# Hybrid layer: gated convolution, pooling and memory attention with split-fp16 products

A Trainium2 kernel in Tile, and a series of changes to it. Each change is traced through the code, then its result is given.

The kernel computes one layer for 1024 prompt tokens and 64 sample tokens: gated convolution, pooling and memory-attention branches, then a normalised output projection with a residual. Operands are split into high and low fp16 parts, and `mm3` issues three matmuls per product; `pair` builds each two-by-two block product from seven `mm_op` groups that accumulate in PSUM tiles of tag `pm`. The list `stages` holds loads, operand preparation, products and evacuations, and the main loop emits loads 9 stages and preparation 3 stages ahead. Convolution taps from `conv_q` and generator jobs are emitted between the stages at the paces in `RATES`. Tile derives the semaphores and gives slots by tag: `Q`, `half`, `ws`, `raw` and others in SBUF, `pm` and `pb` in PSUM.

## The inputs

The reference program's inputs, by name, type and shape:

~~~text
x_prompt: float32 [1, 1024, 1024]
x_sample: float32 [8, 8, 1024]
state_pool: float32 [1, 8, 15, 512]
state_conv: float32 [1, 8, 30, 512]
cache_mem_k: float32 [1, 8, 256, 4, 128]
cache_mem_v: float32 [1, 8, 256, 4, 128]
mem_prompt: float32 [1, 256, 1024]
norm_pre: float32 [1, 1024]
norm_post: float32 [1, 1024]
mem_norm: float32 [1, 1024]
w_mem_kv: float32 [1, 1024, 1024]
w_in: float32 [1, 1024, 6656]
pool_w: float32 [1, 4, 128, 128]
pool_scale: float32 [1, 512]
conv_w: float32 [1, 31, 512]
conv_b: float32 [1, 512]
conv_ln_g: float32 [1, 512]
conv_ln_b: float32 [1, 512]
w_branch: float32 [1, 3, 512, 1024]
w_out: float32 [1, 1024, 1024]
~~~

## The kernel

This version passes the check below. Parts that the changes do not touch are left out, as marked.

~~~python
import concourse.bass as bass
import concourse.tile as tile
from concourse import mybir
from concourse.masks import make_identity
from concourse._compat import with_exitstack
F32 = mybir.dt.float32
F16 = mybir.dt.float16
AF = mybir.ActivationFunctionType
ALU = mybir.AluOpType
AX = mybir.AxisListType
P = 128
D = 1024
KT = D // P
S = 1024
DB = 8
DS = 8
NS = DB * DS
T = S + NS
W = 512
WT = W // P
NMEM = 256
H = 4
HD = 128
WINS = (2, 4, 8, 16)
PB = 15
CW = 31
CB = CW - 1
EPS = 1e-6
TOK = [(0, 364), (364, 364), (728, 360)]
HALF = S // 2
NQ = 20
LN_AT = 39
LDPR = (9, 3)
NWS = 7
RATES = [(1.1, 2.2), (1, 1.4), (0.9, 1), (1, 1.2), (2.3, 1.4), (1.1, 1.8), (0.8, 0.9), (1.3, 0.2), (0.8, 1)]
CONV_PINNED = 1
WAIT = "wait"
WS = 16.0
GATE0 = 7 * W
@with_exitstack
def hybrid_layer_kernel(ctx, tc, i, o):
    nc = tc.nc
    cst = ctx.enter_context(tc.tile_pool(name="cst", bufs=1))
    sb = ctx.enter_context(tc.tile_pool(name="sb", bufs=1))
    psp = ctx.enter_context(tc.tile_pool(name="psp", bufs=4, space=bass.MemoryType.PSUM))
    cnt = [0]
    def nm(p):
        cnt[0] += 1
        return f"{p}{cnt[0]}"
    def pm():
        return psp.tile([P, 512], F32, tag="pm", bufs=4, name=nm("pm"))
    def pb():
        return psp.tile([P, 512], F32, tag="pb", bufs=4, name=nm("pb"))
    def Q(shape, dt=F32):
        return sb.tile(shape, dt, tag="Q", bufs=NQ, name=nm("q"))
    def half(shape=(P, HALF), dt=F32):
        return sb.tile(list(shape), dt, tag="half", bufs=5, name=nm("h"))
    def tiny(shape, dt=F32):
        return sb.tile(shape, dt, tag="tiny", bufs=24, name=nm("t"))
    def hilo(src, hi, lo, scale=1.0, eng=None):
        nc.scalar.activation(hi, src, AF.Copy, scale=scale)
        if isinstance(scale, float) and scale == 1.0:
            (eng or nc.vector).tensor_tensor(lo, src, hi, ALU.subtract)
        else:
            nc.vector.scalar_tensor_tensor(lo, src, scale, hi, ALU.mult, ALU.subtract)
    def mm3(out, wx, start=True, stop=True, partial=False, pinned=False):
        n = len(wx)
        for j, (wh, wl, xh, xl) in enumerate(wx):
            ins = nc.tensor.matmul(out, wh, xh, start=start and j == 0, stop=False, skip_group_check=partial)
            if pinned and j == 0:
                tc.keep_in_program_order(ins)
            nc.tensor.matmul(out, wh, xl, start=False, stop=False, skip_group_check=partial)
            nc.tensor.matmul(out, wl, xh, start=False, stop=stop and j == n - 1, skip_group_check=partial)
    jobs, rest = [], []
    conv_q = []
    def job_step():
        for queue in (jobs, rest):
            for _ in range(len(queue)):
                if not queue:
                    break
                g = queue.pop(0)
                try:
                    said = next(g)
                except StopIteration:
                    continue
                queue.insert(1, g)
                if said is not WAIT:
                    return
    def drain_jobs():
        while jobs or rest:
            job_step()
    ready = {}
    def until(what, bi):
        def f():
            while ready.get((what, bi), 0) < WT:
                job_step()
        return f
    def now(what, bi, n=1):
        ready[what, bi] = ready.get((what, bi), 0) + n
    def conv_step(n):
        for _ in range(min(n, len(conv_q))):
            conv_q.pop(0)()
    ident = cst.tile([P, P], F32, name="ident")
    make_identity(nc, ident)
    ones = cst.tile([P, P], F32, name="ones")
    nc.gpsimd.memset(ones, 1.0)
    meanw = cst.tile([P, P], F32, name="meanw")
    nc.gpsimd.memset(meanw, 1.0 / W)
    eps = cst.tile([P, 1], F32, name="eps")
    nc.gpsimd.memset(eps, EPS)
    nc.scalar.activation(tiny([P, 1]), eps, AF.Sqrt)
    def newton(s, v, shape, sc=1.0):
# ... lines 113 to 116 left out
        if n == 1:
            nc.vector.scalar_tensor_tensor(t, r, v, r, ALU.mult, ALU.mult)
        else:
            nc.vector.tensor_tensor(t, r, r, ALU.mult)
            nc.vector.tensor_tensor(t, t, v, ALU.mult)
        nc.vector.tensor_scalar(t, t, -0.5, 1.5, ALU.mult, ALU.add)
        nc.vector.scalar_tensor_tensor(r, r, sc, t, ALU.mult, ALU.mult)
        return r
    def rstd_of(ss, inv_n, sc=1.0):
        p, n = ss.shape
        s = tiny([P, n])[:p]
        nc.scalar.activation(s, ss, AF.Sqrt, scale=inv_n, bias=eps[:p])
        v = tiny([P, n])[:p]
        nc.vector.tensor_scalar(v, ss, inv_n, EPS, ALU.mult, ALU.add)
        return newton(s, v, (p, n), sc)
    def load(src, rows, eng=None):
        x = Q([P, D])
        (eng or nc.sync).dma_start(out=x[:rows], in_=src)
        return x[:rows]
    def rstds(xs):
        ss = tiny([P, len(xs)])[: xs[0].shape[0]]
        for t, x in enumerate(xs):
            nc.scalar.activation(junk[: x.shape[0]], x, AF.Square, accum_out=ss[:, t : t + 1])
        return rstd_of(ss, 1.0 / D)
    BO = cst.tile([P, 7, 2, 4, HALF], F16, name="BO")
# ... lines 142 to 147 left out
    def new_ws():
        return sb.tile([P, 2, 4, P], F16, tag="ws", bufs=NWS, name=nm("ws"))
    def new_raw():
        return sb.tile([P, 4, 2 * P], F32, tag="raw", bufs=4, name=nm("raw"))
    def load_pair(kh, c0):
        raw = new_raw()
        src = i["w_in"][0, kh * HALF : (kh + 1) * HALF, c0 : c0 + 2 * P]
        nc.sync.dma_start(out=raw, in_=src.rearrange("(k p) c -> p k c", p=P))
        return raw
    FIRST = 3 * W
# ... lines 158 to 160 left out
    xs = load(i["x_sample"].rearrange("b s d -> (b s) d"), NS)
    mems = [load(i["mem_prompt"][0, t * P : (t + 1) * P, :], P) for t in range(2)]
    par = half((P, P))
    rows = [("mem_norm", 8), ("pool_scale", 4), ("conv_b", 4), ("conv_ln_g", 4), ("conv_ln_b", 4)]
    r0 = 0
    for name, n in rows:
        nc.sync.dma_start(out=par[r0 : r0 + n, :], in_=i[name].rearrange("a (r c) -> (a r) c", c=P))
        r0 += n
    cwr = half((CW * WT, P))
    nc.sync.dma_start(out=cwr, in_=i["conv_w"].rearrange("a j (r c) -> (a j r) c", c=P))
    B11, B21, B22, T1, T2, T3, T4 = range(7)
    BS = cst.tile([P, 2, KT, NS], F16, name="BS")
    g_pre = cst.tile([P, KT], F32, name="g_pre")
    def scale_x(xs, r, act):
        for t, x in enumerate(xs):
            if act:
                nc.scalar.activation(x, x, AF.Copy, scale=r[:, t : t + 1])
            else:
                nc.vector.tensor_scalar(x, x, r[:, t : t + 1], None, ALU.mult)
    def flip(k, t, bank=pb):
        p = bank()
        for c, x in enumerate(xt[4 * t : 4 * t + 4]):
            nc.tensor.transpose(p[:, c * P : (c + 1) * P], x[:, k * P : (k + 1) * P], ident)
        return p, g_pre[:, k : k + 1]
    def bo(n, k):
        return BO[:, n, 0, k, :], BO[:, n, 1, k, :]
    sg0, mem = {}, {}
    def startup():
        p = pb()
        nc.tensor.transpose(p[:, :KT], gpr, ident[:KT, :KT])
        nc.vector.tensor_copy(g_pre, p[:, :KT])
        w0 = [new_ws() for _ in range(4)]
        hx = [Q([P, 2, HALF]) for _ in range(4)]
        def first_w(j):
            hilo(raw0[j // 2][:, :, (j % 2) * P : (j % 2 + 1) * P], w0[j][:, 0], w0[j][:, 1], WS)
        r = rstds(xt[0:4])
        ps = [flip(k, 0, pb if k < 4 else pm) for k in range(KT - 1)]
        dg = half()
        for t in range(4):
            nc.vector.tensor_scalar(dg[:, t * P : (t + 1) * P], ident, r[:, t : t + 1], None, ALU.mult)
        p = pm()
        for t in range(4):
            nc.tensor.matmul(p[:, t * P : (t + 1) * P], ones, dg[:, t * P : (t + 1) * P], start=True, stop=True)
        rb = half()
        nc.scalar.activation(rb, p, AF.Copy)
        ps.append(flip(KT - 1, 0))
        first_w(0)
        rs_ = []
        for k in range(KT):
            p, gk = ps[k]
            f = hx[k % 4][:, k // 4, :]
            nc.vector.scalar_tensor_tensor(f, p, gk, rb, ALU.mult, ALU.mult)
            hilo(f, *bo(B11 if k < 4 else B21, k % 4), eng=nc.gpsimd if k % 2 else None)
            if k == 2:
                first_w(2)
            if k in (3, 7):
                rs_.append(rstds(xt[k + 1 - k // 4 * 2 : k + 3 - k // 4 * 2]))
        xs_r = rstds([xs])
        mem["r"] = rstds(mems)
        sg0.update({r: Q([P, T]) for r in range(2)})
        def first(r, t0, ops):
            p = pm()
            for kh in range(2):
                w, n = w0[2 * kh + r], ops[kh]
                mm3(p, [(w[:, 0, k, :], w[:, 1, k, :], n(k)[0], n(k)[1]) for k in range(4)], kh == 0, kh == 1)
            nc.scalar.activation(sg0[r][:, t0 : t0 + HALF], p, AF.Sigmoid, scale=1.0 / WS)
        first(0, 0, [lambda k: bo(B11, k), lambda k: bo(B21, k)])
        scale_x(xt[4:6], rs_[0], True)
        scale_x(xt[6:8], rs_[1], False)
        first_w(1)
        first_w(3)
        b12 = [Q([P, 2, 2, HALF], F16) for _ in range(2)]
        tq = [Q([P, 2, HALF]) for _ in range(4)]
        def second_half(k):
            p, gk = flip(k, 1)
            nc.vector.scalar_tensor_tensor(tq[k][:, 0], p, gk, hx[k][:, 0], ALU.mult, ALU.subtract)
            hilo(p, b12[k // 2][:, 0, k % 2], b12[k // 2][:, 1, k % 2], gk)
            p, gk = flip(k + 4, 1)
            nc.vector.scalar_tensor_tensor(tq[k][:, 1], p, gk, tq[k][:, 0], ALU.mult, ALU.subtract)
            hilo(p, *bo(B22, k), gk)
            hilo(tq[k][:, 0], *bo(T1, k), eng=nc.gpsimd)
# ... lines 242 to 250 left out
        for r in range(2):
            first(r, HALF, [lambda k: (b12[k // 2][:, 0, k % 2], b12[k // 2][:, 1, k % 2]), lambda k: bo(B22, k)])
            for k in (2 * r, 2 * r + 1):
                t3, t4 = half(), half()
# ... lines 255 to 258 left out
            if r:
                break
            nc.vector.tensor_scalar(xs, xs, xs_r, None, ALU.mult)
            p = pb()
            for k in range(KT):
                nc.tensor.transpose(p[:, k * NS : (k + 1) * NS], xs[:, k * P : (k + 1) * P], ident[:NS, :NS])
            hs_ = half()
            nc.vector.tensor_tensor(
                hs_.rearrange("p (k n) -> p k n", k=KT), p.rearrange("p (k n) -> p k n", k=KT),
                g_pre.unsqueeze(2).to_broadcast([P, KT, NS]), ALU.mult)
            hilo(hs_, BS[:, 0].rearrange("p k n -> p (k n)"), BS[:, 1].rearrange("p k n -> p (k n)"))
        p = pm()
        for r in range(2):
            for kh in range(2):
# ... lines 273 to 275 left out
    def mem_kv():
        memT = [Q([P, 2, KT // 2, NMEM], F16) for _ in range(2)]
        for t, m in enumerate(mems):
            nc.vector.tensor_scalar(m, m, mem["r"][:, t : t + 1], None, ALU.mult)
        def wload(hf, kp):
            raw = Q([P, 2, W])
            src = i["w_mem_kv"][0, kp * 2 * P : (kp + 1) * 2 * P, hf * W : (hf + 1) * W]
            nc.sync.dma_start(out=raw, in_=src.rearrange("(k p) c -> p k c", p=P))
            return raw
        yield
        for k in range(0, KT, 2):
            p = pb()
            for kk in range(2):
                for t, m in enumerate(mems):
# ... lines 290 to 297 left out
        for hf in range(2):
            pkv = [pb(), pb()]
            nxt = wload(hf, 0)
            for kp in range(4):
# ... lines 302 to 307 left out
                for kk in range(2):
                    k = 2 * kp + kk
                    for m in range(2):
                        sl = slice(m * P, (m + 1) * P)
                        mh, ml = (memT[k // 4][:, part, k % 4, sl] for part in range(2))
                        mm3(pkv[m], [(mh, ml, w[:, 0, kk], w[:, 1, kk])], start=k == 0, stop=k == KT - 1)
            kv = Q([P, 2, W])
            for m in range(2):
                nc.scalar.activation(kv[:, m, :], pkv[m], AF.Copy, scale=1.0 / WS)
            nc.sync.dma_start(out=o["mem_v" if hf else "mem_k"][0, 0].rearrange("(m p) h d -> p m (h d)", p=P), in_=kv)
            yield
            if hf:
# ... lines 320 to 322 left out
            for h in range(0, H, 2):
                p = pb()
                for a in range(2):
                    for m in range(2):
# ... lines 327 to 333 left out
    us = cst.tile([P, WT, DB, CB + DS], F32, name="us")
    es = cst.tile([P, WT, DB, PB + DS], F32, name="es")
    corr = cst.tile([P, WT, 16], F32, name="corr")
    pws = cst.tile([P, 2, WT, P], F16, name="pws")
    def states():
# ... lines 339 to 342 left out
        nc.sync.dma_start(out=stp, in_=i["state_pool"][0].rearrange("b r c -> (b r) c"))
        pwr = Q([P, WT, P])
        nc.sync.dma_start(out=pwr, in_=i["pool_w"][0].rearrange("g c d -> c g d"))
        yield
        for ch in range(WT):
            p = pb()
            for a in range(2):
                nc.tensor.transpose(p[:, a * 120 : (a + 1) * 120], stc[:, a, ch * P : (ch + 1) * P], ident[:120, :120])
            nc.scalar.activation(us[:, ch, :, :CB], p[:, :240].rearrange("p (b j) -> p b j", b=DB), AF.Copy)
            if ch % 2:
                yield
        p = pb()
        for g in range(WT):
            nc.tensor.transpose(p[:, g * 120 : (g + 1) * 120], stp[:, g * P : (g + 1) * P], ident[:120, :120])
        nc.scalar.activation(es[:, :, :, :PB], p[:, :480].rearrange("p (g b j) -> p g b j", g=WT, b=DB), AF.Copy)
        nc.gpsimd.memset(corr, 1.0)
        for g, win in enumerate(WINS):
# ... lines 360 to 367 left out
    rate = [1, 1]
    def mm_op(out, w, n, start, stop, pinned=False):
        mm3(out, [(w[:, 0, k, :], w[:, 1, k, :], BO[:, n, 0, k, :], BO[:, n, 1, k, :]) for k in range(4)], start, stop, True, pinned)
    def mm_smp(out, w, kh, start, stop):
        mm3(out, [(w[:, 0, k, :], w[:, 1, k, :], BS[:, 0, 4 * kh + k, :], BS[:, 1, 4 * kh + k, :]) for k in range(4)], start, stop)
    early = {}
    def pair(c0, dest, block, smp, sc=1.0 / WS, src=None, late=False):
        v = {}
        def ldw(kh):
            def f():
                v["raw", kh] = load_pair(kh, c0)
            return f
        def A(r, kh):
            return src(r, kh) if src else v["raw", kh][:, :, r * P : (r + 1) * P]
        def sop(name, a, b, op):
            out = sb.tile([P, 4, P], F32, tag="sr", bufs=3, name=nm("sr"))
            v[name] = [out[:, k] for k in range(4)] if src else out
            for x, y, z in zip(v[name], a, b) if src else [(out, a, b)]:
                nc.gpsimd.tensor_tensor(x, y, z, op)
        def spl(name, what):
            w = v["w", name] = new_ws()
            if src:
                for k, x in enumerate(what()):
                    hilo(x, w[:, 0, k], w[:, 1, k], 1.0)
            else:
                hilo(what(), w[:, 0], w[:, 1], WS)
        def post(dst, ps, base):
            nc.vector.scalar_tensor_tensor(dst, ps, sc, base, ALU.mult, ALU.add)
        def prep_a11():
            spl("a11", lambda: A(0, 0))
        def prep0():
            if not ahead:
                prep_a11()
            sop("s1", A(1, 0), A(1, 1), ALU.add)
            sop("s2", v["s1"], A(0, 0), ALU.subtract)
        def prep1():
            spl("s1", lambda: v["s1"])
            sop("s4", A(0, 1), v["s2"], ALU.subtract)
        def prep2():
            spl("s2", lambda: v["s2"])
            sop("s3", A(0, 0), A(1, 0), ALU.subtract)
        def prep3():
            spl("a12", lambda: A(0, 1))
        def prep4():
            spl("s3", lambda: v["s3"])
        def prep5():
            spl("a22", lambda: A(1, 1))
            if smp:
                spl("a21", lambda: A(1, 0))
        def prep6():
            spl("s4", lambda: v["s4"])
        def kept(name, ps):
            v[name] = half()
            nc.scalar.activation(v[name], ps, AF.Copy, scale=sc)
        def m0():
            v["b"] = pm()
            mm_op(v["b"], v["w", "a11"], B11, True, False)
        def e0():
            kept("p1", v["b"])
        def m1():
            v["d"] = pm()
            mm_op(v["d"], v["w", "s1"], T1, True, False)
        def m2():
            mm_op(v["b"], v["w", "s2"], T2, False, False)
        def e2():
            kept("u2", v["b"])
        def m3():
            v["a"] = pm()
            mm_op(v["a"], v["w", "a12"], B21, True, True, bool(src) and not late)
        def e3():
            c = dest(0, 0)
            post(c, v["a"], v["p1"])
            block(0, 0, c, None)
        def m4():
            mm_op(v["b"], v["w", "s3"], T3, False, False)
        def e4():
            kept("u3", v["b"])
            c = dest(1, HALF)
            post(c, v["d"], v["u3"])
            block(1, HALF, c, None)
        def m5():
            if smp:
                v["s"] = pm()
                mm_smp(v["s"][:, :NS], v["w", "a11"], 0, True, False)
                mm_smp(v["s"][:, :NS], v["w", "a12"], 1, False, True)
                mm_smp(v["s"][:, NS : 2 * NS], v["w", "a22"], 1, True, False)
                mm_smp(v["s"][:, NS : 2 * NS], v["w", "a21"], 0, False, True)
            mm_op(v["b"], v["w", "a22"], T4, False, True)
        def e5():
            for r in range(2) if smp else ():
                smp(r, v["s"][:, r * NS : (r + 1) * NS])
            block(1, 0, v["b"], sc)
        def m6():
            mm_op(v["d"], v["w", "s4"], B22, False, True)
        def e6():
            c = dest(0, HALF)
            post(c, v["d"], v["u2"])
            block(0, HALF, c, None)
        ahead = not stages
        preps = [prep0, prep1, prep2, prep3, prep4, prep5, prep6]
        mms = [m0, m1, m2, m3, m4, m5, m6]
        evs = [e0, None, e2, e3, e4, e5, e6]
        loads = [] if src else [ldw(0), ldw(1)]
        if late:
            preps = [None, *preps[:5], lambda: (prep5(), prep6())]
        if ahead:
            early.update(
                load=[*loads], first=lambda: (prep_a11(), m0(), e0()),
                second=lambda: (prep3(), m3()))
            loads, preps[3], mms[0], evs[0], mms[3] = [], None, None, None, None
        for j in range(7):
            stages.append([loads if j == 0 else [], preps[j], mms[j], evs[j], [], *rate])
    def after(f):
        stages[-1][4].append(f)
    U, Y = [None] * WT, [None] * WT
    def logistic(dst, src, scale, near_exp):
        if near_exp:
            nc.scalar.activation(dst, src, AF.Tanh, scale=0.5 * scale)
            nc.vector.tensor_scalar(dst, dst, 0.5, 0.5, ALU.mult, ALU.add)
        else:
            nc.scalar.activation(dst, src, AF.Sigmoid, scale=scale)
    def sig_pair(c0, tiles, near_exp=False):
        def tile_of(r):
            if r not in tiles:
                tiles[r] = Q([P, T])
            return tiles[r]
        def dest(r, t0):
            return tile_of(r)[:, t0 : t0 + HALF]
        def block(r, t0, ap, scale):
            logistic(dest(r, t0), ap, scale or 1.0, near_exp)
        def smp(r, ap):
            logistic(tile_of(r)[:, S:], ap, 1.0 / WS, near_exp)
        pair(c0, dest, block, smp)
    def val_pair(ch0, sg):
        def dest(r, t0):
            ch = ch0 + r
            if U[ch] is None:
                U[ch] = Q([P, CB + S])
                nc.gpsimd.memset(U[ch][:, :CB], 0.0)
            return U[ch][:, CB + t0 : CB + t0 + HALF]
        def block(r, t0, ap, scale):
            g = sg[r][:, t0 : t0 + HALF]
            if scale:
                nc.vector.scalar_tensor_tensor(dest(r, t0), ap, scale, g, ALU.mult, ALU.mult)
            else:
                nc.gpsimd.tensor_tensor(ap, ap, g, ALU.mult)
        def smp(r, ap):
            v = lambda z: z.rearrange("p (b s) -> p b s", b=DB)
            nc.vector.scalar_tensor_tensor(us[:, ch0 + r, :, CB:], v(ap), 1.0 / WS, v(sg[r][:, S:]), ALU.mult, ALU.mult)
        pair(2 * W + ch0 * P, dest, block, smp)
    def conv_tap(ch, j):
        def f():
            if j == 0:
                Y[ch] = Q([P, T])
            wj = cw[:, ch, j : j + 1]
            acc, src = Y[ch][:, :S], U[ch][:, j : j + S]
            if j == 0:
                ins = nc.vector.tensor_scalar(acc, src, wj, c_b[:, ch : ch + 1], ALU.mult, ALU.add)
            else:
                ins = nc.vector.scalar_tensor_tensor(acc, src, wj, acc, ALU.mult, ALU.add)
            if CONV_PINNED:
                tc.keep_in_program_order(ins)
        return f
    def conv_samples(ch):
        for b0 in range(0, DB, 4):
            src = us[:, ch, b0 : b0 + 4, :DS]
            src = bass.AP(src.tensor, src.offset, [*src.ap, (1, CW)])
            pr = Q([P, 4, DS, CW])
            nc.gpsimd.tensor_tensor(pr, src, cw[:, ch, :].unsqueeze(1).unsqueeze(1).to_broadcast([P, 4, DS, CW]), ALU.mult)
            yield
            r = tiny2([P, NS])[:, : 4 * DS]
            nc.vector.tensor_reduce(r, pr.rearrange("p b s j -> p (b s) j"), AX.X, ALU.add)
            nc.vector.tensor_scalar(Y[ch][:, S + b0 * DS : S + (b0 + 4) * DS], r, c_b[:, ch : ch + 1], None, ALU.add)
    def tails(name, ch0, prompt, smp, n):
        tl = half((P, 2, 2 * P))
        p = pb()
        cps = []
        for r in range(2):
            c = tiny2([P, NS])
            nc.gpsimd.tensor_copy(c.rearrange("p (b s) -> p b s", b=DB), smp(ch0 + r))
            cps.append(c)
        yield
        for r in range(2):
            nc.tensor.transpose(p[:n, r * P : (r + 1) * P], prompt(ch0 + r), ident)
            nc.tensor.transpose(p[:NS, 256 + r * P : 256 + (r + 1) * P], cps[r], ident)
        nc.scalar.activation(tl[:n, 0, :], p[:n, :256], AF.Copy)
        nc.scalar.activation(tl[:NS, 1, :], p[:NS, 256:], AF.Copy)
        cs = slice(ch0 * P, (ch0 + 2) * P)
        nc.sync.dma_start(out=o[name + "_p"][0, 0, :, cs], in_=tl[:n, 0, :])
        nc.sync.dma_start(out=o[name + "_s"][0][:, n - DS :, cs], in_=tl[:NS, 1, :])
        yield
    def tiny2(shape, dt=F32):
        return sb.tile(shape, dt, tag="tiny2", bufs=2, name=nm("v"))
    def conv_pair(ch0):
        if ch0:
            sg = {}
            sig_pair(3 * W + ch0 * P, sg, True)
        else:
            sg = sg0
        val_pair(ch0, sg)
        def then():
            rest.append(tails("conv", ch0, lambda ch: U[ch][:, S:], lambda ch: us[:, ch, :, CB:], CB))
            for ch in (ch0, ch0 + 1):
                conv_q.extend(conv_tap(ch, j) for j in range(CW))
                conv_q.append(lambda ch=ch: rest.append(conv_samples(ch)))
        after(then)
    def silu_pair(c0, tiles, near_exp=False):
        x = {}
        def tile_of(r):
            if r not in tiles:
                tiles[r] = Q([P, T])
            return tiles[r]
        def dest(r, t0):
            x[r, t0] = half()
            return x[r, t0]
        def block(r, t0, ap, scale):
            d = tile_of(r)[:, t0 : t0 + HALF]
            logistic(d, ap, scale or 1.0, near_exp)
            if scale:
                nc.vector.scalar_tensor_tensor(d, ap, scale, d, ALU.mult, ALU.mult)
            else:
                nc.gpsimd.tensor_tensor(d, ap, d, ALU.mult)
        def smp(r, ap):
            d = tile_of(r)[:, S:]
            logistic(d, ap, 1.0 / WS, near_exp)
            nc.vector.scalar_tensor_tensor(d, ap, 1.0 / WS, d, ALU.mult, ALU.mult)
        pair(c0, dest, block, smp)
    X = [[None] * WT for _ in range(3)]
    qsc = HD**-0.5
    def q_pair(h0, q):
        def dest(r, t0):
            return half()
        def put(r, t0, n, ap, scale):
            if r not in q:
                q[r] = Q([P, 2, T], F16)
            hilo(ap, q[r][:, 0, t0 : t0 + n], q[r][:, 1, t0 : t0 + n], scale or 1.0, nc.gpsimd)
        def block(r, t0, ap, scale):
            put(r, t0, HALF, ap, scale)
        def smp(r, ap):
            put(r, S, NS, ap, qsc / WS)
        pair(5 * W + h0 * P, dest, block, smp, qsc / WS)
    def softmax_rows(pst, n, pr):
        nm_ = tiny([P, n])
        nc.vector.tensor_reduce(nm_, pst, AX.X, ALU.max, negate=True)
        sm = tiny([P, n])
        for a in range(n):
            nc.scalar.activation(pr[:, a, :], pst[:, a, :], AF.Exp, bias=nm_[:, a : a + 1], accum_out=sm[:, a : a + 1])
        rr = tiny([P, n])
        nc.vector.reciprocal(rr, sm)
        for a in range(n):
            nc.vector.tensor_scalar(pr[:, a, :], pr[:, a, :], rr[:, a : a + 1], None, ALU.mult)
    def head(h, q, sx):
        hs = slice(h * HD, (h + 1) * HD)
        for tg in range(2):
# ... lines 622 to 625 left out
            for tp in range(2):
                p = pb().rearrange("p (a m) -> p a m", a=2)
                for a in range(2):
                    tk = (tg * 4 + tp * 2 + a) * P
                    mm3(p[:, a, :], [(q[:, 0, tk : tk + P], q[:, 1, tk : tk + P], kT[:, 0, h, :], kT[:, 1, h, :])])
                softmax_rows(p, 2, prs[:, tp * 2 : tp * 2 + 2, :])
            yield
            pT = Q([P, 2, 2, HALF], F16)
            for c in range(2):
                p = pb()
                for tt in range(4):
                    nc.tensor.transpose(p[:, tt * P : (tt + 1) * P], prs[:, tt, c * P : (c + 1) * P], ident)
# ... lines 638 to 641 left out
            vS = mem["vS"]
            p = pb()
            mm3(p, [(vS[:, 0, c, hs], vS[:, 1, c, hs], pT[:, 0, c, :], pT[:, 1, c, :]) for c in range(2)])
            if X[2][h] is None:
                X[2][h] = Q([P, 2, T], F16)
            ts = slice(tg * HALF, (tg + 1) * HALF)
            xg = sx[h % 2][:, ts]
            nc.vector.tensor_tensor(xg, p, xg, ALU.mult)
# ... lines 650 to 654 left out
    sxs = cst.tile([P, H, NS], F32, name="sxs")
# ... lines 656 to 658 left out
        def then():
            if not qb:
                qb[0] = Q([P, 2, DB, H, H * DS], F16)
                nc.gpsimd.memset(qb[0], 0.0)
            for r in range(2):
                h = h0 + r
                for part in range(2):
                    nc.gpsimd.tensor_copy(
                        qb[0][:, part, :, h, h * DS : (h + 1) * DS], q[r][:, part, S:].rearrange("p (b s) -> p b s", b=DB))
                jobs.append(head(h, q[r], sx))
        after(then)
        silu_pair(6 * W + h0 * P, sx, True)
        def gates():
            sx["done"] = True
            for r in range(2):
                nc.gpsimd.tensor_copy(sxs[:, h0 + r, :], sx[r][:, S:])
        after(gates)
    def sample_attention():
        oS = pb()
        q = qb[0]
        def kload(b):
            kr = Q([P, 2, W])
            nc.sync.dma_start(out=kr, in_=i["cache_mem_k"][0, b].rearrange("(m p) h d -> p m (h d)", p=P))
            return kr
        def vload(b):
            vr = Q([P, 2, W])
            nc.sync.dma_start(out=vr, in_=i["cache_mem_v"][0, b].rearrange("(m p) h d -> p m (h d)", p=P))
            return vr
# ... lines 687 to 730 left out
    E = [None] * WT
    def pin_pair(g0):
        def dest(r, t0):
            g = g0 + r
            if E[g] is None:
                E[g] = Q([P, PB + S])
                nc.gpsimd.memset(E[g][:, :PB], 0.0)
            return E[g][:, PB + t0 : PB + t0 + HALF]
        def block(r, t0, ap, scale):
            if scale:
                nc.scalar.activation(dest(r, t0), ap, AF.Copy, scale=scale)
        def smp(r, ap):
            nc.scalar.activation(es[:, g0 + r, :, PB:], ap.rearrange("p (b s) -> p b s", b=DB), AF.Copy, scale=1.0 / WS)
        pair(g0 * P, dest, block, smp)
    def pool_groups(g0, sp):
        for r in range(2):
# ... lines 747 to 750 left out
            while wid < win:
                nx, nxs = Q([P, ne]), sb.tile([P, ns], F32, tag="esn", bufs=2, name=nm("esn"))
# ... lines 753 to 779 left out
    def pool_pair(g0):
        sp = {}
        pin_pair(g0)
        def then():
            rest.append(tails("pool", g0, lambda g: E[g][:, S:], lambda g: es[:, g, :, PB:], PB))
            jobs.append(pool_groups(g0, sp))
        after(then)
        silu_pair(W + g0 * P, sp)
        after(lambda: sp.update(done=True))
    done = {}
    def layer_norm():
        blocks = [(0, HALF), (HALF, HALF), (S, NS)]
        ntt = S // P + 1
        var = cst.tile([P, ntt], F32, name="var")
        nc.vector.memset(var, 1.0)
        def chan_add(srcs, n):
            a, b = half(), half()
            nc.gpsimd.tensor_tensor(a[:, :n], srcs[0], srcs[1], ALU.add)
            nc.gpsimd.tensor_tensor(b[:, :n], srcs[2], srcs[3], ALU.add)
            nc.gpsimd.tensor_tensor(a[:, :n], a[:, :n], b[:, :n], ALU.add)
            return a
# ... lines 801 to 871 left out
    M = [None] * KT
# ... lines 873 to 879 left out
            def ld(dp=dp, v=v):
                v["raw"] = new_raw()
                src = i["w_branch"][0, bi, :, dp * 2 * P : (dp + 1) * 2 * P]
                nc.sync.dma_start(out=v["raw"], in_=src.rearrange("(k p) c -> p k c", p=P))
            def prep(r, v=v):
                w = v[r] = new_ws()
                hilo(v["raw"][:, :, r * P : (r + 1) * P], w[:, 0], w[:, 1], WS)
# ... lines 887 to 891 left out
                def mm(r=r, t0=t0, n=n, v=v, tn=tn):
                    p = v["p", r, tn] = pb()
                    w = v[r]
                    ts = slice(t0, t0 + n)
                    mm3(p[:, :n], [(w[:, 0, k, :], w[:, 1, k, :], X[bi][k][:, 0, ts], X[bi][k][:, 1, ts]) for k in range(WT)])
                def ev(r=r, t0=t0, n=n, v=v, tn=tn, d=dp * 2 + r, sg=sg):
                    p, g = v["p", r, tn][:, :n], sg[r][:, t0 : t0 + n]
                    nc.vector.scalar_tensor_tensor(g, p, 1.0 / WS, g, ALU.mult, ALU.mult)
                    if last and d >= KT - 2:
                        nc.vector.tensor_tensor(M[d][:, t0 : t0 + n], M[d][:, t0 : t0 + n], g, ALU.add)
                    elif tn == 2 and first:
                        M[d] = sg[r]
                    elif tn == 2:
                        nc.gpsimd.tensor_tensor(M[d], M[d], sg[r], ALU.add)
# ... lines 906 to 920 left out
    def ln_start():
        conv_step(len(conv_q))
        drain_jobs()
        jobs.append(layer_norm())
    def after_ln():
        stages[-LN_AT][4].append(ln_start)
# ... lines 927 to 930 left out
    WO = [None] * KT
    gp = {}
    def wo_load(k):
        def f():
            WO[k] = Q([P, D]) if k < 4 else new_raw().rearrange("p a b -> p (a b)")
            nc.sync.dma_start(out=WO[k], in_=i["w_out"][0, k * P : (k + 1) * P, :])
        return f
    def wo_split(n, kh, ch):
        for k in range(4):
            hilo(WO[4 * kh + k][:, ch * HALF : (ch + 1) * HALF], *bo(n, k), WS)
    def wo_less(kh, ch, a, b):
        for k in range(4):
            x, y, z = (WO[4 * q + k][:, c * HALF : (c + 1) * HALF] for q, c in ((kh, ch), a, b))
            nc.gpsimd.tensor_tensor(x, y, z, ALU.subtract)
    for k in range(KT):
        stages[last_pair + (-3 + k if k < 4 else k - 4)][4].append(wo_load(k))
    for s, f in [
        (0, lambda: (wo_split(B11, 0, 0), wo_less(0, 1, (0, 1), (0, 0)))),
# ... lines 949 to 957 left out
    def x_of(tt):
        m = min(P, T - tt * P)
        x = Q([P, D])[:m]
        src = i["x_prompt"][0, tt * P : tt * P + m, :] if tt < S // P else i["x_sample"].rearrange("b s d -> (b s) d")
        nc.sync.dma_start(out=x, in_=src)
        return x
    xo = {}
    def load_x(*tts):
        def f():
            if not gp:
                gp[0] = Q([P, D])
                nc.sync.dma_start(out=gp[0], in_=i["norm_post"][0:1, :].to_broadcast([P, D]))
            for tt in tts:
                xo[tt] = x_of(tt)
        return f
    class Rows:
        def __init__(self, tt):
            self.tt, self.m, self.halves = tt, min(P, T - tt * P), 0
            self.y, self.ss = Q([P, D])[: self.m], tiny([P, 2])[: self.m]
        def part(self, hf_, ap, sc):
# ... lines 978 to 980 left out
            if self.halves == 2:
                st = tiny([P, 1])[:m]
                nc.vector.tensor_tensor(st, self.ss[:, 0:1], self.ss[:, 1:2], ALU.add)
            nc.vector.scalar_tensor_tensor(self.y[:, cs], ap, sc, gp[0][:m, cs], ALU.mult, ALU.mult)
            if self.halves < 2:
                return
            rr, tt = rstd_of(st, 1.0 / D), self.tt
            dst = o["y_p"][0, tt * P : tt * P + m, :] if tt < S // P else o["y_s"].rearrange("b s d -> (b s) d")
            for hf_ in range(2):
                cs = slice(hf_ * W, (hf_ + 1) * W)
                nc.vector.scalar_tensor_tensor(self.y[:, cs], self.y[:, cs], rr, xo[tt][:, cs], ALU.mult, ALU.add)
                nc.sync.dma_start(out=dst[:, cs], in_=self.y[:, cs])
    def out_pair(t):
        rows = {}
        def of(r):
            if r not in rows:
                rows[r] = Rows(t + 4 * r)
            return rows[r]
        def dest(r, c0):
            return of(r).y[:, c0 : c0 + HALF]
        def block(r, c0, ap, scale):
            of(r).part(c0 // HALF, ap, scale or 1.0)
        pair(None, dest, block, None, src=lambda r, kh: [
            M[4 * kh + k][:, (t + 4 * r) * P : (t + 4 * r + 1) * P] for k in range(4)], late=t == 0)
    smp_out = {}
    def samples_split():
        w = smp_out["x"] = new_ws().rearrange("p a k n -> p (a k n)").rearrange("p (a k n) -> p a k n", a=2, k=KT)
        for k in range(KT):
            hilo(M[k][:, S:], w[:, 0, k], w[:, 1, k])
    def samples_products():
        w = smp_out["x"]
        p = smp_out["p"] = pb()
        for d in range(KT):
            cs = slice(d % 4 * P, (d % 4 + 1) * P)
            ops = [(B11, 0), (B21, 1)] if d < 4 else [(B11, 0), (T1, 0), (B22, 1)]
            mm3(p[:, d * NS : (d + 1) * NS], [
                (BO[:, n, 0, k, cs], BO[:, n, 1, k, cs], w[:, 0, 4 * kh + k], w[:, 1, 4 * kh + k])
                for n, kh in ops for k in range(4)])
    def samples_out():
        ys = smp_out["y"] = half()
        nc.scalar.activation(ys, smp_out["p"], AF.Copy, scale=1.0 / WS)
    def samples_turn():
        rows = Rows(8)
        for hf_ in range(2):
            p = pb()
            for d in range(WT):
                c = (hf_ * WT + d) * NS
                nc.tensor.transpose(p[:NS, d * P : (d + 1) * P], smp_out["y"][:, c : c + NS], ident)
            rows.part(hf_, p[:NS], 1.0)
# ... lines 1030 to 1047 left out
    for _ in start:
        pass
    pps = pb()
    nc.tensor.transpose(pps[:, :r0], par[:r0, :], ident[:r0, :r0])
    nc.tensor.transpose(pps[:, 128 : 128 + CW * WT], cwr, ident[: CW * WT, : CW * WT])
    parT = cst.tile([P, r0], F32, name="parT")
    nc.vector.tensor_copy(parT, pps[:, :r0])
    g_mem = parT[:, 0:8]
    p_sc, c_b, ln_g, ln_b = (parT[:, 8 + 4 * j : 12 + 4 * j] for j in range(4))
    psc = cst.tile([P, WT], F32, name="psc")
    nc.vector.tensor_scalar(psc, p_sc, 1.0 / WS, None, ALU.mult)
    cw = cst.tile([P, WT, CW], F32, name="cw")
    nc.vector.tensor_copy(cw.rearrange("p r j -> p j r"), pps[:, 128 : 128 + CW * WT].rearrange("p (j r) -> p j r", r=WT))
    jobs.append(states())
    jobs.append(mem_kv())
    LD, PR = LDPR
    n = len(stages)
    due = [0, 0]
    for s in range(-LD, n):
        if s + LD < n:
            for f in stages[s + LD][0]:
                f()
        if 0 <= s + PR < n and stages[s + PR][1]:
            stages[s + PR][1]()
        if s < 0:
            continue
        if stages[s][2]:
            stages[s][2]()
        due[0] += stages[s][5]
        due[1] += stages[s][6]
        conv_step(int(due[0]))
        due[0] %= 1
        if stages[s][3]:
            stages[s][3]()
        for f in stages[s][4]:
            f()
        for _ in range(int(due[1])):
            job_step()
        due[1] %= 1
    drain_jobs()
_INS = ["x_prompt", "x_sample", "state_pool", "state_conv", "cache_mem_k", "cache_mem_v", "mem_prompt", "norm_pre",
        "norm_post", "mem_norm", "w_mem_kv", "w_in", "pool_w", "pool_scale", "conv_w", "conv_b", "conv_ln_g",
        "conv_ln_b", "w_branch", "w_out"]
_OUTS = [("y_p", (1, S, D)), ("y_s", (DB, DS, D)), ("pool_p", (1, 1, PB, W)), ("conv_p", (1, 1, CB, W)),
         ("mem_k", (1, 1, NMEM, H, HD)), ("mem_v", (1, 1, NMEM, H, HD)), ("pool_s", (1, DB, PB, W)),
         ("conv_s", (1, DB, CB, W))]
def kernel(**inputs):
    import numpy as np
    import concourse.bacc as bacc
    from concourse.bass_utils import run_bass_kernel_spmd
    nc = bacc.Bacc("TRN2", target_bir_lowering=False, num_devices=1)
    arrays, ins, outs = {}, {}, {}
    for name in _INS:
        a = np.ascontiguousarray(inputs[name])
        arrays[f"in_{name}"] = a
        ins[name] = nc.dram_tensor(f"in_{name}", a.shape, mybir.dt.from_np(a.dtype), kind="ExternalInput").ap()
    for name, shape in _OUTS:
        outs[name] = nc.dram_tensor(f"out_{name}", shape, F32, kind="ExternalOutput").ap()
    with tile.TileContext(nc, schedule_with_timeline_sim=True) as tc:
        hybrid_layer_kernel(tc, ins, outs)
    r = run_bass_kernel_spmd(nc, [arrays], core_ids=[0])
    return tuple(r.results[0][f"out_{name}"] for name, _ in _OUTS)
~~~

## The check

Each version is built for the chip and then run in the instruction-level simulator with its race detector on. The run must end, and the outputs must be finite and agree with the reference within bounds. A version can fail by a data race (a PSUM bank conflict among them), a semaphore race, a deadlock, NaN or inf, wrong values, a read of memory that it has not written, or a refusal by the build. The simulator fills memory that was never written with NaN and refuses most reads of bytes that still belong to an earlier tile. Tile gives a tile its slot at its first write; tiles of one tag take their slots in the order in which the code first writes them, while other ready work may be reordered; a deadlock over slots is found when the kernel is built.

## Change 1, to the kernel above

~~~diff
--- before.py
+++ after.py
@@ -48,9 +48,9 @@
         cnt[0] += 1
         return f"{p}{cnt[0]}"
     def pm():
-        return psp.tile([P, 512], F32, tag="pm", bufs=4, name=nm("pm"))
+        return psp.tile([P, 512], F32, tag="pm", bufs=3, name=nm("pm"))
     def pb():
-        return psp.tile([P, 512], F32, tag="pb", bufs=4, name=nm("pb"))
+        return psp.tile([P, 512], F32, tag="pb", bufs=3, name=nm("pb"))
     def Q(shape, dt=F32):
         return sb.tile(shape, dt, tag="Q", bufs=NQ, name=nm("q"))
     def half(shape=(P, HALF), dt=F32):
@@ -194,7 +194,9 @@
         def first_w(j):
             hilo(raw0[j // 2][:, :, (j % 2) * P : (j % 2 + 1) * P], w0[j][:, 0], w0[j][:, 1], WS)
         r = rstds(xt[0:4])
-        ps = [flip(k, 0, pb if k < 4 else pm) for k in range(KT - 1)]
+        wide = psp.tile([P, S], F32, tag="pc", bufs=1, name=nm("pc"))
+        banks = [pb, pb, pb, lambda: wide[:, :HALF], lambda: wide[:, HALF:], pm, pm]
+        ps = [flip(k, 0, banks[k]) for k in range(KT - 1)]
         dg = half()
         for t in range(4):
             nc.vector.tensor_scalar(dg[:, t * P : (t + 1) * P], ident, r[:, t : t + 1], None, ALU.mult)
@@ -1095,7 +1097,7 @@
     import numpy as np
     import concourse.bacc as bacc
     from concourse.bass_utils import run_bass_kernel_spmd
-    nc = bacc.Bacc("TRN2", target_bir_lowering=False, num_devices=1)
+    nc = bacc.Bacc("TRN2", target_bir_lowering=False, num_devices=1, dynamic_dma_scratch_size=1024)
     arrays, ins, outs = {}, {}, {}
     for name in _INS:
         a = np.ascontiguousarray(inputs[name])
~~~

The change cuts tags `pm` and `pb` to three buffers each, adds a two-bank `pc` tile `wide` whose halves take two of the startup flips, and sets `dynamic_dma_scratch_size=1024`. Two things are to be checked: whether every flip held in `ps` until `rb` exists gets a slot that needs no later release, and whether three `pm` slots cover the accumulators `pair` keeps open together.

Seven flips are written before `rb` exists. By `banks`, flips 0 to 2 are `pb` tiles, flips 3 and 4 are the two 512-column halves of `wide`, and flips 5 and 6 are `pm` tiles. The `pb` tile used for `gpr` is read only by `nc.vector.tensor_copy(g_pre, p[:, :KT])`, which needs no flip, so its slot comes back. The `ones` products behind `rb` take the third `pm` slot. So `rb` is computed with no flip released. Flip 7 is a fourth `pb` tile; it waits for the `scalar_tensor_tensor` of k = 0, which reads only flip 0, `g_pre` and `rb`. The banks come to 3 + 3 + 2 = 8. Every printed `dma_start` goes through `nc.sync`, whose descriptors are generated in hardware, so the smaller scratch holds back none of them.

In `pair`, `v["b"]` is open from `m0` to `e5` and `v["d"]` from `m1` to `e6`. `v["a"]` ends at its `post` in `e3`, and `v["s"]` begins in `m5`, so those two share one slot. For the first pair `early` opens `b` and `a`, and `d` makes three. The next `m0` follows `e6`. Three `pm` slots cover each of these cases.

Verdict: it passes the check.

Result: the version passed the check.

## Change 2, to the kernel above

~~~diff
--- before.py
+++ after.py
@@ -28,7 +28,7 @@
 EPS = 1e-6
 TOK = [(0, 364), (364, 364), (728, 360)]
 HALF = S // 2
-NQ = 20
+NQ = 23
 LN_AT = 39
 LDPR = (9, 3)
 NWS = 7
@@ -1095,7 +1095,7 @@
     import numpy as np
     import concourse.bacc as bacc
     from concourse.bass_utils import run_bass_kernel_spmd
-    nc = bacc.Bacc("TRN2", target_bir_lowering=False, num_devices=1)
+    nc = bacc.Bacc("TRN2", target_bir_lowering=False, num_devices=1, dynamic_dma_scratch_size=256)
     arrays, ins, outs = {}, {}, {}
     for name in _INS:
         a = np.ascontiguousarray(inputs[name])
~~~

The change raises `NQ` from 20 to 23 and passes `dynamic_dma_scratch_size=256` to `Bacc`. Two things are to be checked: whether a scratch of 256 is accepted by the build and suffices for every DMA that draws on it, and whether three more `Q` slots of the tag's largest tile fit in the SBUF then available.

Every printed `dma_start` is issued through `nc.sync`, and `load` falls back to it in each printed call. The Trainium skill's "DMA: Bandwidth & Descriptors" states that DMAs issued from SP have their descriptors generated in hardware, and that only GpSimd-issued DMAs write them to rings in SBUF. `nc.gpsimd` appears in the printed code with `memset`, `tensor_copy` and `tensor_tensor`, never with a DMA. The 256 bytes still form 16 whole descriptors of 16 bytes, and no printed transfer asks for one.

The largest `Q` tiles are `Q([P, T])`, 1088 × 4 = 4352 bytes per partition, and `Q([P, 2, T], F16)`, 2 × 1088 × 2 = 4352. `Q([P, CB + S])` needs 4216 and `Q([P, D])` 4096. Three more slots cost 13056 bytes. The Trainium skill's "SBUF — State Buffer" puts the usual scratch at 16 KiB per partition, so a scratch of 256 frees 16128 bytes. The slots fit in that alone, with 3072 bytes over, and no other tile changes size. Additional slots of a tag remove waits for a slot and add none.

Verdict: it passes the check.

Result: the version passed the check.

## Change 3, to the kernel above

~~~diff
--- before.py
+++ after.py
@@ -48,9 +48,9 @@
         cnt[0] += 1
         return f"{p}{cnt[0]}"
     def pm():
-        return psp.tile([P, 512], F32, tag="pm", bufs=4, name=nm("pm"))
+        return psp.tile([P, 512], F32, tag="pm", bufs=3, name=nm("pm"))
     def pb():
-        return psp.tile([P, 512], F32, tag="pb", bufs=4, name=nm("pb"))
+        return psp.tile([P, 512], F32, tag="pb", bufs=3, name=nm("pb"))
     def Q(shape, dt=F32):
         return sb.tile(shape, dt, tag="Q", bufs=NQ, name=nm("q"))
     def half(shape=(P, HALF), dt=F32):
~~~

The change reduces the PSUM tags `pm` and `pb` from four buffers to three each and leaves every use of them as it was. Two things are to be checked: whether three `pm` slots cover the accumulators that `pair` holds open at once, and whether in `startup` the flips in `ps` and the `pm` tile behind `rb` can all get slots before any flip is released.

In `pair`, `v["b"]` is open from `m0` to `e5` and `v["d"]` from `m1` to `e6`; `v["a"]` is last read by its `post` in `e3`, before `m5` first writes `v["s"]`. That is three `pm` tiles at once, so this place holds.

In `startup`, `ps` holds seven flips: k = 0 to 3 from `pb`, k = 4 to 6 from `pm`. Flips 0 to 2 fill the three `pb` slots once the `gpr` tile is copied out, and flip 3 finds none. Flips 4 to 6 fill the three `pm` slots. Each flip is read only by `nc.vector.scalar_tensor_tensor(f, p, gk, rb, ALU.mult, ALU.mult)`, so none is released before `rb` exists.

`rb` is copied from the `p = pm()` that the `ones` products write, a fourth `pm` tile. Those matmuls wait for a `pm` slot; the slots wait for the readers of flips 4 to 6; these readers wait for `rb`; `rb` waits for the matmuls. Flip 3 waits on the same `rb` through flips 0 to 2. The circle is closed, and the build finds a deadlock.

Verdict: it deadlocks.

Result: the version deadlocked.

~~~text
DeadlockException: Deadlock detected!
Tile pb37_167 (needed by I-168, InstMatmult from kernel.py::183) is waiting for a slot of tag 'pb' of pool 'psp' (bufs=3); all of that tag's slots are held by pb34_152, pb35_157, pb36_162.
Tile pm42_192 (needed by I-193, InstMatmult from kernel.py::203) is waiting for a slot of tag 'pm' of pool 'psp' (bufs=3); all of that tag's slots are held by pm38_172, pm39_177, pm40_182.
Tile raw146_855 (needed by I-856, InstDMACopy from kernel.py::155) is waiting for a slot of tag 'raw' of pool 'sb' (bufs=4); all of that tag's slots are held by raw104_630, raw105_632, raw18_121, raw19_123.
Tile ws108_639 (needed by I-640, InstActivation from kernel.py::61) is waiting for a slot of tag 'ws' of pool 'sb' (bufs=7); all of that tag's slots are held by ws106_634, ws21_128, ws22_129, ws23_130, ws24_131, ws77_372, ws82_408.
[cut]
~~~
